# A change to a kernel

A Trainium2 kernel in raw Bass. Each change is traced through the code before it is run; then its result is given, and at the end why.

## The inputs

From the reference program:

~~~python
D_MODEL = 1024
BATCH = 1
SEQ = 256
DEPTH = 4
N_MIXERS = 3
HEAD_DIM = 64
RMS_EPS = 1e-6
NSA_HEADS = 16
NSA_GROUPS = 4
NSA_REP = NSA_HEADS // NSA_GROUPS
NSA_KV = NSA_GROUPS * HEAD_DIM
CMP_BLOCK = 32
CMP_STRIDE = 16
CMP_HIDDEN = 256
SLC_BLOCK = 64
SLC_TOPK = 16
WINDOW = 512
WIN_QBLOCK = 128
NSA_Q_CHUNK = 64
NSA_IN = NSA_HEADS * HEAD_DIM + 6 * NSA_KV + 3 * NSA_HEADS
NSA_SPLITS = [NSA_HEADS * HEAD_DIM + i * NSA_KV for i in range(7)]
MOBA_HEADS = 16
MOBA_BLOCK = 256
MOBA_TOPK = 3
MOBA_Q_CHUNK = 32
CONV_WIDTH = 3
D_FF = -(-8 * D_MODEL // (3 * 256)) * 256
DEPTH_2 = 2
GRID_W = 64
CTX_LEN = 256
Q_BLOCK = 128
ROPE_THETA = 10000.0
LN_EPS = 1e-5
D_FF_2 = 4 * D_MODEL
MLA_HEADS = 8
MLA_Q_RANK = 512
MLA_KV_RANK = 256
MLA_NOPE = 128
MLA_ROPE = 64
MLA_V = 128
NA_HEADS = 16
NA_HEAD_DIM = D_MODEL // NA_HEADS
NA_WIN_ROWS = 8
NA_WIN_COLS = 16
GQA_HEAD_DIM = 128
GQA_Q_HEADS = D_MODEL // GQA_HEAD_DIM
GQA_KV_HEADS = GQA_Q_HEADS // 4
def setup_inputs(seed=0):
    out = dict(first_inputs(seed))
    for name, value in second_inputs(seed + 1).items():
        if name != "x":
            out[name + "_2"] = value
    return out
def setup_inputs(seed=0):
    import zlib
    import numpy as np
    out = dict(_drawn_inputs(seed))
    spreads = {}
    factors = {'norm_final': 3.011,
     'nsa_cmp_pos_k': 6.396,
     'mla_q_norm_2': 8.0,
     'mla_kv_norm_2': 8.0,
     'na_b_qkv_2': 8.0,
     'na_rpb_2': 8.0}
    for name, (base, spread) in spreads.items():
        noise = np.random.default_rng([zlib.crc32(name.encode()), seed]).standard_normal(out[name].shape)
        drawn = base * np.exp(spread * noise) if base else spread * noise
        out[name] = __import__('jax').numpy.asarray(drawn.astype(out[name].dtype))
    for name, factor in factors.items():
        out[name] = (out[name] * factor).astype(out[name].dtype)
    return out
~~~

## The kernel

This version passes the check below. Parts that the changes do not touch are left out, as marked.

~~~python
from contextlib import ExitStack
import concourse.bass as bass
from concourse import mybir
from concourse.alu_op_type import AluOpType as ALU
import numpy as np
ACT = mybir.ActivationFunctionType
F32 = mybir.dt.float32
F32R = mybir.dt.float32r
AX_X = mybir.AxisListType.X
P = 128
D = 1024
S = 256
KD = D // P
HD = 64
GROUPS, REP, HEADS = 4, 4, 16
KV = GROUPS * HD
CMP_BLOCK, CMP_STRIDE, CMP_HIDDEN = 32, 16, 256
N_CMP = (S - CMP_BLOCK) // CMP_STRIDE + 1
CS = 16
# ... lines 20 to 32 left out
LAT = slice(S, 2 * S)
HALF_TURN = [i ^ 16 for i in range(32)]
CTX = slice(0, S)
ALL = slice(0, 2 * S)
TILES = 16
UC = TILES * P
# ... lines 39 to 54 left out
SLOTS = 3
# ... lines 56 to 107 left out
def program(nc, weights, small, x_t, c_rows, ctx_t, na_bias, na_bv, out_t):
    with ExitStack() as ctx:
        def sem(name):
            return ctx.enter_context(nc.semaphore(name))
        def sb(name, shape, dt=F32):
            return ctx.enter_context(nc.sbuf_tensor(name, shape, dt))
        w_hi = sb("w_hi", [P, SLOTS, UC], F32R)
        w_lo_at = nc.sbuf_base
        w_lo = sb("w_lo", [P, SLOTS, UC], F32R)
# ... lines 117 to 121 left out
        hid_hi, hid_lo = hid_both[:, 0], hid_both[:, 1]
# ... lines 123 to 127 left out
        qk = sb("qk", [P, 2 * KD, 2 * S])
        qk_r = nc.alloc_sbuf_tensor_at("qk_r", [P, 2 * KD, 2 * S], F32R, offset=qk_at)
        v_sb = sb("v_sb", [P, 4, D])
        pe_sb = sb("pe_sb", [P, 5, 2 * S])
        p_ring = sb("p_ring", [P, 3, 2 * S])
        t_at = nc.sbuf_base
        t_ring = sb("t_ring", [P, 2, 2 * S])
        t_ring_r = nc.alloc_sbuf_tensor_at("t_ring_r", [P, 2, 2 * S], F32R, offset=t_at)
        sm = sb("sm", [P, N_SMALL])
        mod = sb("mod", [P, MOD_TILES, 2])
        gate = sb("gate", [P, 2, 3 * HEADS])
        k_cmp = sb("k_cmp", [P, 2, 2 * CS])
        negmax = sb("negmax", [P, 4, 4])
        sums = sb("sums", [P, 4, 4])
        recip = sb("recip", [P, 4, 4])
# ... lines 143 to 148 stand in the diff
        ln_stat = sb("ln_stat", [P, 3, 4])
        low_stat = sb("low_stat", [P, 2, 4])
        cmp_max = sb("cmp_max", [P, 2 * HEADS])
        cmp_sum = sb("cmp_sum", [P, 2 * HEADS])
        q_sb, k_sb = qk[:, 0:KD], qk[:, KD:2 * KD]
        sq_sum = p_ring[:, 0, 0:S]
        ln_sum, ln_sq = p_ring[:, 2, :], p_ring[:, 1, :]
# ... lines 156 to 158 left out
        na_k_hi = [h[:, c:c + 2 * S] for h in (hid_hi, hid_lo) for c in (6 * 2 * S, 7 * 2 * S, 10 * 2 * S)]
        na_k_hi += [t_ring_r[:, j, :] for j in range(2)]
        ps = ctx.enter_context(nc.psum_tensor("ps", [P, 8, 512], F32))
# ... lines 162 to 168 left out
        CMP_SUM = (5, 6)
# ... lines 170 to 173 left out
        ident, ones = col("ident", 0, P), col("ones", 0, P)
        small_loaded, rest_loaded, x_loaded = sem("small_loaded"), sem("rest_loaded"), [sem("x_loaded0"), sem("x_loaded1")]
        landed = [sem(f"landed{i}") for i in range(SLOTS)]
        hi_split, lo_split = sem("hi_split"), sem("lo_split")
        unit_done = sem("unit_done")
        mid_ready = sem("mid_ready")
        taken = {r: sem(f"taken_{r}") for r in "ADE"}
        c_loaded, c_late_loaded, ada_landed = sem("c_loaded"), sem("c_late_loaded"), [sem("ada_landed0"), sem("ada_landed1")]
        ada_sum, c_late_ready = sem("ada_sum"), sem("c_late_ready")
        res_sq, res_acc, sum_done = sem("res_sq"), sem("res_acc"), sem("sum_done")
        std_ready = sem("std_ready")
        ln = {e: sem(f"ln_{e}") for e in ("pair", "shift", "squared", "added", "summed", "mean", "totals", "var", "std",
                                          "recip", "spread")}
        recip_ready, spread_done = sem("recip_ready"), sem("spread_done")
        centered, x_norm = sem("centered"), sem("x_norm")
        normed, norm_hi, operand = sem("normed"), sem("norm_hi"), sem("operand")
        hid_f, hid_h, hid_ready = sem("hid_f"), sem("hid_h"), sem("hid_ready")
        low_copied, gate_scaled, silu_done = sem("low_copied"), sem("gate_scaled"), sem("silu_done")
        dve_step, act_step = sem("dve_step"), sem("act_step")
        att = {n: {e: sem(f"{n}_{e}") for e in ("s_ready", "s_taken", "exp_done", "p_ready", "t_ready",
# ... lines 194 to 200 stand in the diff
        low = {e: sem(f"low_{e}") for e in ("squared", "totals", "std", "recip", "spread")}
        low_high = {e: sem(f"low_high_{e}") for e in "qk"}
        low_split = {e: sem(f"low_split_{e}") for e in "qk"}
        na_high = {e: sem(f"na_high_{e}") for e in "qk"}
        na_split = {e: sem(f"na_split_{e}") for e in "qk"}
        bias_loaded = [sem(f"bias_loaded{i}") for i in range(4)]
        plain_high, plain_ready, rows_ready = sem("plain_high"), sem("plain_ready"), sem("rows_ready")
        plain_scaled, plain_relu = sem("plain_scaled"), sem("plain_relu")
        bv_loaded, stored, x_final, x_shared = sem("bv_loaded"), sem("stored"), sem("x_final"), sem("x_shared")
# ... lines 210 to 214 left out
        def unit(cnt, rings, banks=None):
            u, made = cnt.next("unit"), []
            for j, ring in enumerate(rings):
# ... lines 218 to 232 left out
        def tail(cnt):
            units, made = [cnt.next("unit") for _ in range(2)], []
            for c in (CTX, LAT):
                for i, ring in enumerate("DA"):
                    for m in range(2):
                        p = cnt.next(ring)
                        ends = c == LAT and m == 1
# ... lines 240 to 244 left out
        def causal_pair(tile, q_tile, k_tile, v_of, first, last, gate_at=None, cmp=None):
# ... lines 246 to 323 left out
            return hid_f32[0][:, at + i % PAIR_SLOTS * w:at + (i % PAIR_SLOTS + 1) * w]
        def turned_slots(name):
            return MOBA_TURNED if name == "moba0" else PAIR_SLOTS
        def t_pair(name, i):
            w, slots = 2 * WIDTH[name], turned_slots(name)
            at = 0 if name == "na0" else FT * S - slots * w
            return hid_f32[1][:, at + i % slots * w:at + (i % slots + 1) * w]
        NEG_SCALE = {"nsa0": -HD ** -0.5, "nsa1": -HD ** -0.5, "moba0": -HD ** -0.5,
# ... lines 332 to 345 stand in the diff
        c_act = [X[:, KD // 2 * j:KD // 2 * (j + 1), CTX] for j in range(2)]
        ada_w = pe_sb[:, 1:5, :].rearrange("p (s a) n -> p s (a n)", s=2)
        p_cmp = k_sb[:, 6:8, :].rearrange("p a n -> p (a n)")
        cq_hi, cq_lo = (h[:, 0:QR * 2 * S].rearrange("p (k t) -> p k t", k=QR) for h in (hid_hi, hid_lo))
        ckv_hi, ckv_lo = (h[:, QR * 2 * S:(QR + KR) * 2 * S].rearrange("p (k t) -> p k t", k=KR) for h in (hid_hi, hid_lo))
        low_row = [p_ring[:, 1, :], p_ring[:, 2, :]]
        low_sq = [k_sb[:, 0, :], k_sb[:, 1, :]]
        turn_cos, turn_sin = k_sb[:, 2, 0:S], k_sb[:, 2, S:2 * S]
# ... lines 354 to 356 left out
        mlp_hi, mlp_lo = (h[:, 0:KD * 2 * S].rearrange("p (k t) -> p k t", k=KD) for h in (hid_hi, hid_lo))
        plain_hi, plain_lo = (h[:, 6 * S:6 * S + KD * PLAIN].rearrange("p (k t) -> p k t", k=KD) for h in (hid_hi, hid_lo))
        last_hi, last_lo = ([h[:, c:c + S] for c in [S * k for k in range(6)] + [20 * S, 21 * S]] for h in (hid_hi, hid_lo))
        mean_row = p_ring[:, 2, LAT]
        plain_out = [p_ring[:, j, LAT] for j in range(2)]
        by_hi, by_lo = (h[:, 0:KD * S].rearrange("p (k t) -> p k t", k=KD) for h in (hid_hi, hid_lo))
# ... lines 363 to 405 left out
        def _(pe):
            cnt = Counts()
            n = dict(tile=0, hid=0, ln=0, chain=0, squares=0, res=0, recip=0, unit=None, fresh=None)
            def mm(out, stationary, moving, start, stop):
                return nc.tensor.matmul(out, stationary, moving, start=start, stop=stop)
# ... lines 411 to 449 left out
            def tm(out, slot, cols, xs):
                for k, (xh, xl) in enumerate(xs):
                    c = cols(k)
                    weights_at(c)
                    mm(out, xh, w_hi[:, slot, c], k == 0, False)
                    mm(out, xl, w_hi[:, slot, c], False, False)
                    last = mm(out, xh, w_lo[:, slot, c], False, k == len(xs) - 1)
                return last
            def start_unit(rings):
                u, made = unit(cnt, rings)
                begin(u)
                return u, made
            def start_product(ring, p):
                wait(pe, taken[ring], p - 1)
            def fm_unit(rings, xs, tile_at=None, each=False, between=None):
                u, made = start_unit(rings)
                T = xs[0][0].shape[-1]
# ... lines 467 to 484 left out
            def value_part(last_unit, tiles, tokens):
                if not last_unit:
                    last_unit["unit"], last_unit["made"] = start_unit("D" * tiles)
                for tt in tokens:
                    bank, p, (ready, _) = last_unit["made"][tt]
                    start_product("D", p)
                    tm(ps[:, bank, 0:KV], last_unit["unit"] % SLOTS, lambda k: slice(k * KV, (k + 1) * KV), raw_tokens(tt)).then_inc(ready, 1)
            def tm_unit(xs_of, halves, width, ncols):
                u, made = start_unit("D" * len(halves))
                for (bank, p, (ready, _)), (tt, c0) in zip(made, halves):
                    start_product("D", p)
                    tm(ps[:, bank, 0:ncols], u % SLOTS, lambda k: slice(k * width + c0, k * width + c0 + ncols),
                       xs_of(tt)).then_inc(ready, 1)
# ... lines 498 to 532 left out
            def out_units(src, tile_ready, between=None, begun=0, many=4, first="D"):
                for i in range(begun, many):
                    fm_unit(2 * ("D" if i else first), src, None if i else lambda k: pe.wait_ge(tile_ready, k + 1), i == 0,
                            between if i == 1 else None)
            def shift_mean(T):
                pe.wait_ge(ln["pair"], n["ln"] + 1)
                mm(ps[:, STAT, 0:T], ones, ln_sum[:, 0:T], True, True).then_inc(ln["shift"], 1)
            def layer_mean(c, bank):
                pe.wait_ge(ln["summed"], n["chain"])
                mm(ps[:, bank, 0:c.stop - c.start], ones, ln_sum[:, c], True, True).then_inc(ln["mean"], 1)
# ... lines 543 to 584 left out
                        last = fm_tile(ps[:, q["bank"], 0:S], q["u"] % SLOTS, q["m"] * KD + k, xs[k], k == 0, k == KD - 1)
# ... lines 586 to 592 left out
            def attention(name, src, last_values):
# ... lines 594 to 605 left out
                            last = fm_tile(ps[:, bank, :], out["unit"] % SLOTS, j * KD + k, src[k], k == 0, k == KD - 1)
# ... lines 607 to 629 left out
                for i in range(N + 2):
                    if i == 1:
                        last_values()
                    if i < N:
                        wait(pe, a["s_taken"], 2 * i - 2)
                        both = items[2 * i:2 * i + 2]
# ... lines 636 to 698 left out
                            last = fm_tile(ps[:, bank, 0:S], out["unit"] % SLOTS, j * KD + k, src[k], k == 0, k == KD - 1)
# ... lines 700 to 723 left out
            WIDE = 4 * GROUPS * CS
            def wide(x, i):
                return x[:, i * GROUPS * CS:(i + 1) * GROUPS * CS].unsqueeze(1).to_broadcast([P, 4, GROUPS * CS])
            def raw_tokens(tt):
                return [(a_hi[:, k, tt * P:tt * P + P], a_lo[:, k, tt * P:tt * P + P]) for k in range(KD)]
            def run_nsa(j):
                operands()
                a = parts(a_hi, a_lo, CTX)
                fm_unit("AA", a, between=norm_at)
# ... lines 733 to 753 stand in the diff
                        compress(kv, h)
# ... lines 755 to 767 stand in the diff
                def gates(ks):
                    for k in ks:
                        xh, xl = a[k]
                        c = slice(c0 + k * 3 * HEADS, c0 + (k + 1) * 3 * HEADS)
                        weights_at(c)
                        out = ps[0:3 * HEADS, gb, 0:S]
                        mm(out, w_hi[:, u % SLOTS, c], xh, k == 0, False)
                        mm(out, w_hi[:, u % SLOTS, c], xl, False, False)
                        last = mm(out, w_lo[:, u % SLOTS, c], xh, False, k == KD - 1)
                    return last
                def compressed_values(groups):
                    for g in groups:
                        last = tm(ps[:, vb, g * HD:(g + 1) * HD], u % SLOTS, lambda m: slice(2 * P + m * HD, 2 * P + (m + 1) * HD),
                                  [(vg_hi[:, (m * GROUPS + g) * P:(m * GROUPS + g + 1) * P],
                                    vg_lo[:, (m * GROUPS + g) * P:(m * GROUPS + g + 1) * P]) for m in range(2)])
# ... lines 783 to 789 left out
                pe.wait_ge(nsa[j]["gelu_ready"], 1)
# ... lines 791 to 794 left out
                pe.wait_ge(nsa[j]["gelu_ready"], 2)
# ... lines 796 to 804 left out
                last.then_inc(nsa[j]["gates_t"], 1)
# ... lines 806 to 825 left out
                compressed_scores(1).then_inc(nsa[j]["cmp_scores"], 1)
                def beside(i):
                    if i == 0:
                        value_piece(0, 1)
                        pe.wait_ge(nsa[j]["cmp_added"], 4 * (j + 1))
                        pair_scores(f"nsa{j}", 1, PAIR_S[1])
                        value_piece(1, 0)
                    if i == 2:
                        pe.wait_ge(nsa[j]["gates"], j + 1)
                    if i == 3:
                        pe.wait_ge(nsa[j]["cmp_t_taken"], 2)
                        drained()
                def behind(i):
                    if i == 2:
                        turned = att[f"nsa{j}"]["t_taken"]
                        value_piece(1, 1)
                        pe.wait_ge(nsa[j]["cmp_p"], j + 1)
# ... lines 843 to 848 left out
                        last.then_inc(nsa[j]["cmp_t"], 1)
# ... lines 850 to 852 left out
            def run_moba(_):
# ... lines 854 to 886 left out
                def lower_values():
                    u, made = unit(cnt, "AA")
                    for tt, (_, p, (ready, _)) in enumerate(made):
                        value_part(u, 1, tt, p).then_inc(ready, 1)
# ... lines 891 to 1034 left out
            def run_mla(_):
# ... lines 1036 to 1050 left out
                def values(products):
                    for i in products:
                        tt, c0 = i // 2, 512 * (i % 2)
                        bank, p, (ready, _) = made[i]
                        start_product("D", p)
                        tm(ps[:, bank, :], u % SLOTS, lambda k: slice(k * D + c0, k * D + c0 + 512),
                           [(ckv_hi[:, k, tt * P:tt * P + P], ckv_lo[:, k, tt * P:tt * P + P]) for k in range(KR)]).then_inc(ready, 1)
# ... lines 1058 to 1141 left out
        def _(act):
            cnt = Counts()
            n = dict(std=0, sum=0, tile=0, normed=0, ln=0, chain=0, squares=0, norm=0, low=0, step=0)
            def step(ins):
                ins.then_inc(act_step, 1)
                n["step"] += 1
            def split(u):
                wait(act, landed[u % SLOTS], 16 * (u // SLOTS + 1))
                for c in halves(UNIT_WIDTHS[u]):
                    nc.scalar.copy(w_hi[:, u % SLOTS, c], raw(u, c)).then_inc(hi_split, 1)
            def split_half(u, j):
# ... lines 1153 to 1155 left out
                nc.scalar.copy(w_hi[:, u % SLOTS, c], raw(u, c)).then_inc(hi_split, 1)
            def ahead(u):
                if u + 2 < U:
                    split(u + 2)
            def next_unit(rings):
                return unit(cnt, rings)
# ... lines 1162 to 1168 left out
            def high_tile(dst, src):
# ... lines 1170 to 1172 left out
                nc.scalar.copy(dst, src).then_inc(norm_hi, 1)
# ... lines 1174 to 1180 left out
            def residual_tile(made, k, gain, ring="D"):
# ... lines 1182 to 1201 left out
            def layer_units(cols, T, layer, then=None, first="D"):
# ... lines 1203 to 1231 left out
                if then:
# ... lines 1233 to 1235 left out
                    nc.scalar.copy(r_row[:, :], ps[:, SPREAD, 0:T]).then_inc(rows_ready, 1)
# ... lines 1237 to 1291 left out
            def attention(name, last_value):
                a, items = att[name], ITEMS[name]
                N = len(items) // 2
                for i in range(N + 2):
# ... lines 1296 to 1305 left out
                    for x in range(2 * i - 4, 2 * i - 2):
                        if 0 <= x and items[x]["last"]:
                            act.wait_ge(a["pv_done"], x + 1)
                            t = items[x]["tile"]
                            nc.scalar.copy(a_hi[:, t, :], ps[:, MLA_O[t % 2], :]).then_inc(a["o_hi"], 1)
                    b = i - 1
                    if 0 <= b < N:
# ... lines 1313 to 1315 left out
                        nc.scalar.copy(t_ring[:, 0:2, :].rearrange("p e (n r c) -> p r (e n) c", r=2, c=HD), turned).then_inc(a["t_taken"], 1)
# ... lines 1317 to 1326 left out
            def pair_copy(name, b, banks):
# ... lines 1328 to 1331 left out
                nc.scalar.copy(t_pair(name, b).rearrange("p (n r c) -> p r n c", r=2, c=HD), turned).then_inc(att[name]["t_taken"], 1)
            def pair_high(name, b, banks):
                act.wait_ge(att[name]["pv_done"], b + 1)
                t = ITEMS[name][b]["tile"]
                nc.scalar.copy(a_hi[:, t, LAT], ps[:, banks[t % 2], 0:S]).then_inc(att[name]["o_hi"], 1)
# ... lines 1337 to 1354 left out
            def skip(rings, times=1):
                for _ in range(times):
                    u, _ = next_unit(rings)
                    ahead(u)
            def run_nsa(j):
# ... lines 1360 to 1373 left out
                        act.dma_start(c_act[h], c_rows[:, h].rearrange("p (a b) -> p a b", b=S)).then_inc(c_loaded, 16)
                skip("AA")
                skip("DD")
                act.wait_ge(taken["A"], cnt.n["A"])
                act.wait_ge(taken["D"], cnt.n["D"])
                q_spare = q_sb[:, :, S:2 * S].rearrange("p (a e) t -> p a e t", e=2)
                for e in range(2):
                    act.dma_start(q_spare[half(1 - e), :, e, :],
# ... lines 1382 to 1394 stand in the diff
                skip("AA")
# ... lines 1396 to 1408 stand in the diff
                for e in range(2):
                    for pair in range(2):
                        g = 2 * pair + e
                        ins = nc.scalar.copy(k_cmp[half(e), pair, e * CS:(e + 1) * CS], ps[half(e), bank, g * CS:(g + 1) * CS])
                ins.then_inc(taken["A"], 1)
                bank, p, (ready, count) = made[1]
                wait(act, ready, count)
                nc.scalar.copy(gates_t, ps[0:3 * HEADS, bank, 0:S]).then_inc(taken["A"], 1)
                ahead(u)
                act.wait_ge(s["gates_t"], j + 1)
                for tt in range(2):
                    ins = nc.scalar.activation(gate[:, tt, :], ps[:, GATE_BANK, tt * 3 * HEADS:(tt + 1) * 3 * HEADS], ACT.Sigmoid,
                                               scale=stat[:, tt:tt + 1])
# ... lines 1422 to 1439 left out
                def behind(i):
                    if i == 1:
                        window_values(1)
                        act.wait_ge(s["cmp_t"], j + 1)
                        for b in range(2):
                            nc.scalar.copy(v_sb[:, 2, b * 512:(b + 1) * 512], ps[:, PAIR_T[b], :]).then_inc(s["cmp_t_taken"], 1)
# ... lines 1446 to 1449 left out
            def run_moba(_):
                def exps(i):
                    pair_exps("moba0", i)
                def copy(i):
                    pair_copy("moba0", i, MOBA_T)
                def high(i):
# ... lines 1456 to 1494 left out
            def run_conv(_):
                skip("AD", KD)
                for i in range(4):
                    u, made = next_unit("DD")
                    for k in (2 * i, 2 * i + 1):
                        act.wait_ge(taken["D"], made[k % 2][1] + 1)
                        nc.scalar.copy(by_hi[:, k, :], conv_out[:, k, :]).then_inc(conv_hi, 1)
                    ahead(u)
                mixer_ends(col("norm_ffn", 2 * KD, KD), "A")
            def run_ffn(i):
# ... lines 1505 to 1508 left out
                def gate_up(j):
# ... lines 1510 to 1515 left out
                    nc.scalar.copy(low_slot, ps[:, at, S:2 * S]).then_inc(low_copied, 1)
# ... lines 1517 to 1521 left out
                    nc.scalar.copy(hid_hi[:, (h - h0) * S:(h - h0 + 1) * S], t_ring[:, h % 2, 0:S]).then_inc(hid_h, 1)
# ... lines 1523 to 1526 left out
                def down(k):
# ... lines 1528 to 1535 left out
                    nc.scalar.copy(down_low, ps[:, bank, S:2 * S]).then_inc(low_copied, 1)
# ... lines 1537 to 1571 left out
            def run_mla(_):
# ... lines 1573 to 1595 left out
                low_tiles(made, "D", cq_hi[:, 2:4, :], col("q_norm", 2, 2))
# ... lines 1597 to 1604 left out
                for i in range(2):
                    u, made = next_unit("AAAA")
                    for m in range(4):
                        act.wait_ge(taken["A"], made[m][1] + 1)
                        nc.scalar.copy(a_hi[:, 4 * i + m, :], q_sb[:, 4 * i + m, :]).then_inc(low_high["q"], 1)
# ... lines 1610 to 1614 left out
                for h in range(MLA_H):
                    act.wait_ge(taken["A"], made[h][1] + 1)
                    nc.scalar.copy(k_hi[:, h, :], k_sb[:, h, :]).then_inc(low_high["k"], 1)
                vu, made = next_unit("D" * 8)
                def value(i):
                    bank, p, (s_, count) = made[i]
                    tt, c = divmod(i, 2)
# ... lines 1622 to 1632 left out
            def run_mlp(i):
# ... lines 1634 to 1646 left out
                def plain_up(j):
                    u, _ = next_unit(PLAIN_RINGS[j])
                    ahead(u)
                    for m in range(2):
# ... lines 1651 to 1660 left out
                        nc.scalar.copy(last_hi[k], y).then_inc(hid_h, 1)
# ... lines 1662 to 1689 left out
            def run_na(_):
# ... lines 1691 to 1695 left out
                for i in range(4):
                    ring = "DAEA"[i]
                    u, made = next_unit(2 * ring)
                    for m in range(2):
# ... lines 1700 to 1703 left out
                        nc.scalar.activation(k_sb[:, k, :], ps[:, bank, :], ACT.Identity, bias=col("na_bk", k)).then_inc(taken[ring], 1)
# ... lines 1705 to 1735 left out
        def _(dve):
# ... lines 1737 to 1739 left out
            def step(ins):
                ins.then_inc(dve_step, 1)
                n["step"] += 1
            def sync():
                dve.wait_ge(dve_step, n["step"])
            def minus(out, a, b):
                return v.tensor_tensor(out, a, b.bitcast(F32), ALU.subtract)
            def split(u):
                for j, c in enumerate(halves(UNIT_WIDTHS[u])):
                    wait(dve, hi_split, 2 * u + j + 1)
                    minus(w_lo[:, u % SLOTS, c], raw(u, c), w_hi[:, u % SLOTS, c]).then_inc(lo_split, 1)
            def ahead(u):
                if u + 2 < U:
                    split(u + 2)
            def next_unit(rings):
                return unit(cnt, rings)
            def skip(rings, times=1):
                for _ in range(times):
                    u, _ = next_unit(rings)
                    ahead(u)
# ... lines 1760 to 1833 left out
            def layer_begins(res, cols, T, r0, first="D", split_ahead=True):
# ... lines 1835 to 1841 left out
                def shifted(k):
# ... lines 1843 to 1852 left out
                for q in range(2):
                    shifted(q).then_inc(centered, 1)
                dve.wait_ge(taken["D"], made[0][1] + 1)
                shifted(2).then_inc(centered, 1)
                residual(3, made[1])
                dve.wait_ge(taken["D"], made[1][1] + 1)
                shifted(3).then_inc(centered, 1)
# ... lines 1860 to 1881 left out
            def layer_units(res, cols, T, then=None, first="D"):
# ... lines 1883 to 1886 left out
                residual, shifted = layer_begins(res, cols, T, r0, first, False)
# ... lines 1888 to 1953 left out
            def split_half(u, j):
                wait(dve, hi_split, 2 * u + j + 1)
                c = halves(UNIT_WIDTHS[u])[j]
                minus(w_lo[:, u % SLOTS, c], raw(u, c), w_hi[:, u % SLOTS, c]).then_inc(lo_split, 1)
            def stream_layer(res, first="D"):
# ... lines 1959 to 1962 left out
                _, shifted = layer_begins(res, ALL, 2 * S, r0, first)
# ... lines 1964 to 1971 left out
                    v.scalar_tensor_tensor(x, ps[:, q["bank"], 0:S], mods(*res, q["k"], int(q["c"] == CTX)), x, ALU.mult, ALU.add
                                           ).then_inc(taken[q["ring"]], 1)
# ... lines 1974 to 1990 left out
                def low(k, s_):
# ... lines 1992 to 1994 left out
                    minus(a_lo[:, k, c], turn_slot[k % 2], a_hi[:, k, c]).then_inc(operand, 1)
# ... lines 1996 to 2071 left out
            def pair_normalize(name, b):
# ... lines 2073 to 2078 left out
                if g is not None:
                    sync()
                    both = recip[:, b % 4, :].rearrange("p (e r) -> p e r", e=2)
# ... lines 2082 to 2089 left out
            def pair_low(name, t, banks):
                dve.wait_ge(att[name]["o_hi"], t + 1)
                minus(a_lo[:, t, LAT], ps[:, banks[t % 2], 0:S], a_hi[:, t, LAT]).then_inc(att[name]["o_ready"], 1)
# ... lines 2093 to 2109 left out
            def attention(name):
# ... lines 2111 to 2113 left out
                for i in range(N + 2):
# ... lines 2115 to 2131 left out
                    for x in range(2 * i - 4, 2 * i - 2):
                        if 0 <= x and items[x]["last"]:
# ... lines 2134 to 2136 left out
                            minus(a_lo[:, t, :], ps[:, MLA_O[t % 2], :], a_hi[:, t, :]).then_inc(a["o_ready"], 1)
# ... lines 2138 to 2141 left out
            def evict_values(tokens, made, unit_col, width, add=None):
                for tt in tokens:
                    m = made[tt]
                    bank = ready(m)
                    dst = v_sb[:, tt, unit_col:unit_col + width]
                    if add is None:
                        ins = v.tensor_scalar(dst, ps[:, bank, 0:width], stat[:, tt:tt + 1], None, ALU.mult)
                    else:
                        ins = v.tensor_tensor(dst, ps[:, bank, 0:width], add, ALU.add)
                    ins.then_inc(taken["D"], 1)
            def run_nsa(j):
                s = nsa[j]
                if cnt.n["unit"] == 0:
                    gain = col("norm_mix", 0, KD)
                    step(v.memset(sq_sum, 0.0))
                    sync()
                    split(0)
                    for k in range(KD):
                        if k % (KD // 2) == 0:
                            dve.wait_ge(x_loaded[2 * k // KD], 16)
                        raw_low(k, gain)
                        add_square()
                    dve.wait_ge(rest_loaded, 16)
                    split(1)
                norm_row(inverted=j > 0)
                v_rep = [h.rearrange("p (m g r c) -> p m g r c", m=2, g=GROUPS, r=REP) for h in (vg_hi, vg_lo)]
                blocks = blk_f.rearrange("p (kv l g c) -> p kv l g c", kv=2, l=16, g=GROUPS)
                step(v.memset(blk_f.rearrange("p (n c) -> p n c", c=CS)[:, :, N_CMP:CS], 0.0))
                def add_positions(kv, shifted, pars=(0, 1)):
                    for par in pars:
                        pos = sm[half(par), SMALL["pos"].start + (j * 2 + kv) * 16:SMALL["pos"].start + (j * 2 + kv) * 16 + 16]
                        for pair in range(2):
                            e = 1 - par if shifted else par
                            g = 2 * pair + e
                            if shifted:
                                src = q_sb[half(par), kv * GROUPS + g, S:2 * S]
                            else:
                                src = k_sb[half(par), 4 + kv, pair * S:(pair + 1) * S]
                            src = src.rearrange("p (c o) -> p c o", o=CMP_STRIDE)
                            for late in range(2):
                                at = src[:, late:late + N_CMP, par:CMP_STRIDE:2].rearrange("p c l -> p l c")
                                ps_ = pos[:, late * 8:late * 8 + 8].unsqueeze(2).to_broadcast([HD, 8, N_CMP])
                                ins = v.tensor_tensor(blocks[half(par), kv, late * 8:late * 8 + 8, g, 0:N_CMP], at, ps_, ALU.add)
                    if pars[-1] == 1:
                        ins.then_inc(s["blocks"], 1)
# ... lines 2187 to 2195 stand in the diff
                    u, made = next_unit(2 * ring)
                    scaled(made[0], dst(0), ring)
                    between(u)
                    scaled(made[1], dst(1), ring)
                    ahead(u)
                def first_positions(kv):
                    dve.wait_ge(taken["AD"[kv]], before[kv] + 2)
                    add_positions(kv, False)
                def moved_positions(kv):
                    dve.wait_ge(s["shifted"], 32)
                    add_positions(kv, True)
# ... lines 2207 to 2222 left out
                skip("")
                ahead(scaled_unit(queries(3)))
                step(v.memset(vg_hi.bitcast(F32), 0.0))
                blocks_low(1)
                skip("")
                ahead(keys(0))
                step(v.memset(vg_lo.bitcast(F32), 0.0))
                skip("")
                ahead(keys(1))
                step(v.memset(p_cmp, 0.0))
                skip("")
                dve.wait_ge(s["blocks_ready"], 2)
# ... lines 2235 to 2250 stand in the diff
                sync()
                for m in range(2):
                    ins = minus(v_rep[1][:, m, :, :, 0:CS], rep[m], v_rep[0][:, m, :, :, 0:CS])
                ins.then_inc(s["gelu_ready"], 1)
                ahead(values_unit)
                ahead(u)
                v_blk = v_sb[:, 3, :].rearrange("p (g r d) -> p g r d", g=GROUPS, r=REP)
                bank = ready(made[2])
                for r in range(REP):
                    rows = slice(32 * r, 32 * r + 32)
                    ins = v.tensor_copy(v_blk[rows, :, r, :], ps[rows, bank, 0:KV].rearrange("p (g d) -> p g d", g=GROUPS))
                ins.then_inc(taken["D"], 1)
                pair_reduce(f"nsa{j}", 0, PAIR_S[0])
                dve.wait_ge(s["cmp_scores"], j + 1)
                rows3 = cmp_s.rearrange("p (n c) -> p n c", c=CS)
                for b in range(2):
                    mask = sm[:, SMALL["cmp_mask"].start + b * CS:SMALL["cmp_mask"].start + (b + 1) * CS]
# ... lines 2268 to 2279 left out
                def beside(i):
# ... lines 2281 to 2292 left out
                    v.tensor_tensor(p_cmp.rearrange("p (n c) -> p n c", c=32)[:, :, 0:CS], rows3,
                                    cmp_sum[:, :].unsqueeze(2).to_broadcast([P, 2 * HEADS, CS]), ALU.mult).then_inc(s["cmp_p"], 1)
# ... lines 2295 to 2352 left out
            def run_conv(_):
# ... lines 2354 to 2363 left out
                    v.tensor_tensor(conv_z[:, k, :], ps[:, bank, 0:S], c, ALU.mult).then_inc(taken["D"], 1)
# ... lines 2365 to 2378 left out
                def low(k):
                    dve.wait_ge(conv_hi, k + 1)
                    minus(by_lo[:, k, :], conv_out[:, k, :], by_hi[:, k, :]).then_inc(conv_ready, 1)
# ... lines 2382 to 2387 left out
                        v.tensor_tensor(y, ps[:, bank, 0:S], y, ALU.mult).then_inc(taken["D"], 1)
# ... lines 2389 to 2394 left out
            def run_ffn(i):
# ... lines 2396 to 2405 left out
                def gate_up(j):
                    u, made = unit(cnt, "AD", pair_banks(j))
                    h = cnt.next("hid")
                    both, y = gate_up_slot[j % 2], t_ring[:, h % 2, 0:S]
                    low_part()
                    v.tensor_tensor(both, ps[:, made[0][0]:made[1][0] + 1, 0:S], low_slot, ALU.add).then_inc(taken["A"], 1)
                    dve.wait_ge(taken["A"], made[0][1] + 1)
                    v.tensor_tensor(both[:, 0], both[:, 0], r_row[:, :], ALU.mult).then_inc(gate_scaled, 1)
# ... lines 2414 to 2416 left out
                    v.tensor_tensor(y, both[:, 0], both[:, 1], ALU.mult).then_inc(taken["D"], 1)
# ... lines 2418 to 2420 left out
                    minus(hid_lo[:, c], y, hid_hi[:, c]).then_inc(hid_ready, 1)
# ... lines 2422 to 2429 left out
                def down(k):
# ... lines 2431 to 2443 left out
                    v.tensor_tensor(x, x, total, ALU.add).then_inc(taken["D"], 1)
# ... lines 2445 to 2455 left out
                    if i == 3:
                        n["tile"] += 1
                        dve.wait_ge(norm_hi, n["tile"])
                        minus(a_lo[:, k, CTX], norm_slot[k % 2], a_hi[:, k, CTX]).then_inc(operand, 1)
# ... lines 2460 to 2463 left out
            def run_enter(_):
                norm_row()
                split(cnt.n["unit"] + 2)
                for k in range(KD + 1):
# ... lines 2468 to 2471 left out
                    if k >= 1:
                        n["tile"] += 1
                        dve.wait_ge(norm_hi, n["tile"])
                        minus(a_lo[:, k - 1, LAT], norm_slot[(k - 1) % 2], a_hi[:, k - 1, LAT]).then_inc(operand, 1)
# ... lines 2476 to 2483 left out
            def run_mla(_):
# ... lines 2485 to 2512 left out
                low_tiles(0, made, "D", cq_hi[:, 2:4, :], cq_lo[:, 2:4, :], col("q_norm", 2, 2))
# ... lines 2514 to 2529 left out
                def query_low(h):
                    dve.wait_ge(low_high["q"], h + 1)
                    minus(a_lo[:, h, :], q_sb[:, h, :], a_hi[:, h, :]).then_inc(low_split["q"], 1)
# ... lines 2533 to 2567 left out
                def key_low(h):
                    dve.wait_ge(low_high["k"], h + 1)
                    minus(k_lo[:, h, :], k_sb[:, h, :], k_hi[:, h, :]).then_inc(low_split["k"], 1)
                u, made = next_unit("A" * 8)
                for h in range(MLA_H):
                    bank = ready(made[h])
                    v.tensor_tensor(k_sb[:, h, :], ps[:, bank, :], low_row[1], ALU.mult).then_inc(taken["A"], 1)
# ... lines 2575 to 2583 left out
            def run_mlp(i):
# ... lines 2585 to 2590 left out
                def up(q, ring="A", split_ahead=True):
                    u, made = next_unit(2 * ring)
                    for m in range(2):
# ... lines 2594 to 2602 left out
                        minus(lo[k][:, 0:T], y, hi[k][:, 0:T]).then_inc(hid_ready, 1)
# ... lines 2604 to 2607 left out
                def hidden_low(k):
                    r, h = cnt.next("relu"), cnt.next("hid")
                    dve.wait_ge(hid_h, h + 1)
                    minus(last_lo[k], t_ring[:, r % 2, CTX], last_hi[k]).then_inc(hid_ready, 1)
# ... lines 2612 to 2637 left out
                def modulated_low(k):
                    n["tile"] += 1
                    dve.wait_ge(norm_hi, n["tile"])
                    minus(a_lo[:, k, LAT], plain_out[k % 2], a_hi[:, k, LAT]).then_inc(operand, 1)
# ... lines 2642 to 2702 left out
            def run_na(_):
# ... lines 2704 to 2706 left out
                for i in range(4):
# ... lines 2708 to 2711 left out
                    for m in range(2):
# ... lines 2713 to 2715 left out
                        minus(k_lo[:, k, :], k_sb[:, k, :], na_k_hi[k]).then_inc(na_split["k"], 1)
                for i in range(4):
                    u, made = next_unit("AA")
                    ahead(u)
                    for m in range(2):
# ... lines 2721 to 2723 left out
                        minus(na_q_lo[:, k, :], q_sb[:, k, LAT], na_q_hi[:, k, :]).then_inc(na_split["q"], 1)
# ... lines 2725 to 2870 left out
    for at, (kind, _) in enumerate(STREAM):
# ... lines 2872 to 2889 left out
~~~

## The check

Each version is built for the chip and then run in the instruction-level simulator with its race detector on. The run must end, and the outputs must be finite and agree with the reference within bounds. A version can fail by a data race, a semaphore race, a deadlock, NaN or inf, wrong values, a read of memory that it has not written, or a refusal by the build. The simulator fills memory that was never written with NaN and refuses most reads of bytes that still belong to an earlier tile.

## Change 1, to the kernel above

~~~diff
--- before.py
+++ after.py
@@ -143,6 +143,7 @@
         mod_g, mod_b = sb("mod_g", [P, KD, 2]), sb("mod_b", [P, KD, 2])
         alpha_g, alpha_b = sb("alpha_g", [P, KD]), sb("alpha_b", [P, KD])
         spare = sb("spare", [P, 1])
+        fold = sb("fold", [P, P // 2])
         stat = sb("stat", [P, S // P])
         r_row = sb("r_row", [P, S])
         plain_gb = sb("plain_gb", [P, 2, 2])
@@ -194,7 +195,7 @@
                                                 "t_taken", "pv_done", "o_hi", "o_ready")}
                for n in ("nsa0", "nsa1", "moba0", "mla0", "na0")}
         nsa_once = {e: sem(e) for e in ("gelu_t", "gates_t", "gates", "cmp_scores", "cmp_added", "cmp_shifted", "cmp_exp", "cmp_p", "cmp_t")}
-        nsa = [{e: sem(f"{e}{j}") for e in ("shifted", "blocks", "blocks_hi", "blocks_ready", "gelu", "gelu_ready", "cmp_t_taken")} | nsa_once
+        nsa = [{e: sem(f"{e}{j}") for e in ("shifted", "blocks", "blocks_hi", "blocks_ready", "gelu_raw", "gelu", "gelu_ready", "cmp_t_taken")} | nsa_once
                for j in range(2)]
         conv_hi, conv_ready = sem("conv_hi"), sem("conv_ready")
         ctx_loaded, rope_ready, mods_ready = sem("ctx_loaded"), sem("rope_ready"), sem("mods_ready")
@@ -332,14 +333,16 @@
                      "mla0": -float(np.float32((NOPE + ROPE) ** -0.5)), "na0": -1.0}
         blk_f = v_sb[:, 2:4, :].rearrange("p a n -> p (a n)")
         NB = 2 * 16 * GROUPS * CS
-        blk_hi, blk_lo = hid_hi[:, 0:NB], hid_lo[:, 0:NB]
-        kg_hi = hid_hi[:, NB:NB + 2 * GROUPS * CS]
-        kg_lo = hid_lo[:, NB:NB + 2 * GROUPS * CS]
-        G0 = NB + 2 * GROUPS * CS
+        blk_n = blk_f.rearrange("p (n c) -> p n c", c=GROUPS * CS)
+        blk = hid_hi[:, 0:2 * NB]
+        blk_hi, blk_lo = (blk.rearrange("p (n x c) -> p n x c", x=2, c=GROUPS * CS)[:, :, x, :] for x in range(2))
+        kg_hi, kg_lo = (hid_lo[:, x * 2 * GROUPS * CS:(x + 1) * 2 * GROUPS * CS] for x in range(2))
+        G0 = 4 * GROUPS * CS
         GN = 2 * GROUPS * REP * 32
-        vg_hi, vg_lo = hid_hi[:, G0:G0 + GN], hid_lo[:, G0:G0 + GN]
+        vg_hi, vg_lo = (hid_lo[:, G0 + x * GN:G0 + (x + 1) * GN] for x in range(2))
         cmp_s = pe_sb[:, 0, :]
-        gel = k_sb[0:GROUPS * CS, 4, 0:2 * CMP_HIDDEN]
+        gel_raw = k_sb[:, 4, 0:2 * CMP_HIDDEN]
+        gel = k_sb[:, 5, 0:4 * GROUPS * CS]
         GEL_BANK = 4
         GATE_BANK = 5
         gates_t = t_ring[0:3 * HEADS, 0, 0:S]
@@ -733,21 +736,36 @@
                 fm_unit("DD", a)
                 for _ in range(3):
                     fm_unit("AA", a)
+                N = GROUPS * CS
                 def values_unit():
-                    tm_unit(raw_tokens, [(0, 0), (1, 0)], KV, KV)
-                N = GROUPS * CS
+                    u, made = start_unit("DD")
+                    for tt, (bank, p, (ready, _)) in enumerate(made):
+                        start_product("D", p)
+                        tm(ps[:, bank, 0:KV], u % SLOTS, lambda k: slice(k * KV, (k + 1) * KV), raw_tokens(tt)).then_inc(ready, 1)
+                        if tt == 0:
+                            folded()
+                def folded():
+                    pe.wait_ge(nsa[j]["gelu_raw"], 2)
+                    for kv in range(2):
+                        for m in range(2):
+                            c = kv * CMP_HIDDEN + m * P
+                            last = mm(ps[:, GEL_BANK, (2 * kv + m) * N:(2 * kv + m + 1) * N], gel_raw[:, c:c + P], fold[:, :], True, True)
+                    last.then_inc(nsa[j]["gelu_t"], 1)
                 def compress(kv, h):
                     u, _ = unit(cnt, "")
                     begin(u)
                     pe.wait_ge(nsa[j]["blocks_ready"], kv + 1)
                     for l in range(8):
-                        at = slice((kv * 16 + h * 8 + l) * N, (kv * 16 + h * 8 + l + 1) * N)
+                        at = (kv * 16 + h * 8 + l) * 2 * N
                         c = slice(l * CMP_HIDDEN, (l + 1) * CMP_HIDDEN)
                         weights_at(c)
-                        out = ps[0:N, CMP_SUM[kv], 0:CMP_HIDDEN]
-                        mm(out, blk_hi[:, at], w_hi[:, u % SLOTS, c], h == 0 and l == 0, False)
-                        mm(out, blk_lo[:, at], w_hi[:, u % SLOTS, c], False, False)
-                        last = mm(out, blk_hi[:, at], w_lo[:, u % SLOTS, c], False, h == 1 and l == 7)
+                        both, high = ps[:, CMP_SUM[kv], 0:CMP_HIDDEN], ps[0:N, CMP_SUM[kv], 0:CMP_HIDDEN]
+                        ends = h == 1 and l == 7
+                        if not ends:
+                            mm(both, blk[:, at:at + 2 * N], w_hi[:, u % SLOTS, c], h == 0 and l == 0, False)
+                        last = nc.tensor.matmul(high, blk[:, at:at + N], w_lo[:, u % SLOTS, c], start=False, stop=False, skip_group_check=True)
+                        if ends:
+                            last = mm(both, blk[:, at:at + 2 * N], w_hi[:, u % SLOTS, c], False, True)
                     last.then_inc(unit_done, 1)
                 for kv in range(2):
                     for h in range(2):
@@ -755,13 +773,6 @@
                         if (kv, h) != (1, 1):
                             fm_unit("AA", a)
                 values_unit()
-                pe.wait_ge(nsa[j]["gelu"], 2)
-                for kv in range(2):
-                    for m in range(2):
-                        c = kv * CMP_HIDDEN + m * P
-                        last = nc.tensor.transpose(ps[:, GEL_BANK, (2 * kv + m) * N:(2 * kv + m + 1) * N], gel[:, c:c + P],
-                                                   ident[0:N, 0:N])
-                last.then_inc(nsa[j]["gelu_t"], 1)
                 u, [(kb, kp, (k_ready, _)), (gb, gp, (g_ready, _)), (vb, vp, (v_ready, _))] = start_unit("AAD")
                 c0 = 2 * P + 2 * HD
                 start_product("A", gp)
@@ -1382,13 +1393,12 @@
                                   k_sb[half(e), 4:6, :].rearrange("p a (b t) -> p (a b) t", b=2)).then_inc(s["shifted"], 16)
                 skip("AA", 2)
                 def blocks_high(kv):
-                    c = slice(kv * NB // 2, (kv + 1) * NB // 2)
                     act.wait_ge(s["blocks"], kv + 3)
-                    nc.scalar.copy(blk_hi[:, c], blk_f[:, c]).then_inc(s["blocks_hi"], 1)
-                def gelu(kv, u):
+                    nc.scalar.copy(blk_hi[:, 16 * kv:16 * kv + 16, :], blk_n[:, 16 * kv:16 * kv + 16, :]).then_inc(s["blocks_hi"], 1)
+                def sums_out(kv, u):
                     act.wait_ge(unit_done, u + 1)
-                    nc.scalar.activation(gel[:, kv * CMP_HIDDEN:(kv + 1) * CMP_HIDDEN], ps[0:GROUPS * CS, CMP_SUM[kv], 0:CMP_HIDDEN],
-                                         ACT.Gelu_apprx_tanh).then_inc(s["gelu"], 1)
+                    nc.scalar.copy(gel_raw[:, kv * CMP_HIDDEN:(kv + 1) * CMP_HIDDEN], ps[:, CMP_SUM[kv], 0:CMP_HIDDEN]
+                                   ).then_inc(s["gelu_raw"], 1)
                 blocks_high(0)
                 skip("AA")
                 skip("")
@@ -1396,13 +1406,16 @@
                 blocks_high(1)
                 skip("")
                 skip("AA")
-                gelu(0, cnt.n["unit"] - 2)
+                sums_out(0, cnt.n["unit"] - 2)
                 skip("")
                 skip("AA")
                 u, _ = next_unit("")
-                gelu(1, u)
+                sums_out(1, u)
                 ahead(u)
-                skip("DD")
+                u, _ = next_unit("DD")
+                act.wait_ge(s["gelu_t"], j + 1)
+                nc.scalar.activation(gel, ps[:, GEL_BANK, 0:4 * GROUPS * CS], ACT.Gelu_apprx_tanh).then_inc(s["gelu"], 1)
+                ahead(u)
                 u, made = next_unit("AAD")
                 bank, p, (ready, count) = made[0]
                 wait(act, ready, count)
@@ -2187,9 +2200,9 @@
                 def keys(br):
                     return scaled_unit(lambda pair: k_sb[:, 2 * br + pair, 0:S])
                 def blocks_low(kv):
-                    c = slice(kv * NB // 2, (kv + 1) * NB // 2)
+                    c = slice(16 * kv, 16 * kv + 16)
                     dve.wait_ge(s["blocks_hi"], kv + 1)
-                    minus(blk_lo[:, c], blk_f[:, c], blk_hi[:, c]).then_inc(s["blocks_ready"], 1)
+                    minus(blk_lo[:, c, :], blk_n[:, c, :], blk_hi[:, c, :]).then_inc(s["blocks_ready"], 1)
                 def compressed(kv):
                     return lambda pair: k_sb[:, 4 + kv, pair * S:(pair + 1) * S]
                 def unit_around(dst, between, ring="A"):
@@ -2235,16 +2248,17 @@
                 step(v.memset(v_sb[:, 3, :], 0.0))
                 if j == 0:
                     step(v.memset(k_cmp[:, :, :], 0.0))
+                    step(v.tensor_tensor(fold[:, :], ident[:, 0:P // 2], ident[:, P // 2:P], ALU.add))
                 values_unit, made = next_unit("DD")
                 evict_values(range(2), made, 0, KV)
                 u, made = next_unit("AAD")
                 N = GROUPS * CS
-                dve.wait_ge(s["gelu_t"], j + 1)
-                k_gel = ps[:, GEL_BANK, 0:2 * N]
+                dve.wait_ge(s["gelu"], 1)
+                k_gel = gel[:, 0:2 * N]
                 step(v.tensor_copy(kg_hi, k_gel))
                 sync()
                 minus(kg_lo, k_gel, kg_hi).then_inc(s["gelu_ready"], 1)
-                rep = [ps[:, GEL_BANK, (2 + m) * N:(3 + m) * N].rearrange("p (g c) -> p g c", g=GROUPS).unsqueeze(2)
+                rep = [gel[:, (2 + m) * N:(3 + m) * N].rearrange("p (g c) -> p g c", g=GROUPS).unsqueeze(2)
                        .to_broadcast([P, GROUPS, REP, CS]) for m in range(2)]
                 for m in range(2):
                     step(v.tensor_copy(v_rep[0][:, m, :, :, 0:CS], rep[m]))
~~~

### Trace

1. The hunks in order:
- `fold`: a new SBUF tensor [128, 64] F32, 256 bytes per partition.
- Semaphores: `gelu_raw` is added for each j, so two more.
- Views: `blk` covers `hid_hi[:, 0:2 * NB]`, with high and low halves interleaved by 64 columns. `kg_*` and `vg_*` move into `hid_lo`. `gel_raw` is `k_sb[:, 4]` and `gel` is `k_sb[:, 5]`.
- PE: `values_unit` calls `folded()` after token tile 0. `compress` writes 128 partitions of `CMP_SUM[kv]`. The transposes and the PE wait on `gelu` are removed.
- ACT: `sums_out` copies the sums and increments `gelu_raw`. The Gelu follows `gelu_t`.
- DVE `blocks_low`: strided slices of 16 groups.
- DVE tail: `fold` is computed when j == 0, and `gel` is read from SBUF after `gelu`.

2. Space and views. NB = 2·16·4·16 = 2048, so `blk` takes columns 0 to 4095 of `hid_hi`. GN = 2·4·4·32 = 1024 and G0 = 256, so `hid_lo` is used up to 2304. `last_hi` uses `hid` columns up to 22·256 = 5632, so both fit. The growth of 256 bytes is small, and the full space total cannot be formed from the printed lines.

3. Does the interleave index correctly? `blk_n` is [P, 32, 64], and group kv·16+l holds positions 2l and 2l+1. `at = (kv*16+h*8+l)*2*N` steps 128 columns. First trip kv=0,h=0,l=0: at=0. Middle kv=0,h=1,l=3: at=11·128=1408. Last kv=1,h=1,l=7: at=31·128=3968, ending at 4096. The first N columns are the high half and the next N the low half. This closes.

4. Does `compress` accumulate properly? The first matmul, `both` with start true, covers 128 partitions and columns 0:256. The Trainium skill's PSUM page says that such a write clears the bank's bits and sets those of its columns. `high` then adds on partitions 0:64 with start false, and the last `both` has stop true. Rows 0:64 hold hi·w_hi + hi·w_lo, and rows 64:128 hold lo·w_hi. Their sum equals the old three products. This closes.

5. Is the fold arithmetically right? `fold[p, n] = ident[p, n] + ident[p, 64+n]`, so it is one where p mod 64 = n. `mm(out, gel_raw[:, c:c+P], fold)` gives out[f, n] = raw[n, f] + raw[64+n, f]: a transpose and a sum in one. Four outputs of 64 columns fill columns 0:256 of bank 4. Each start clears bits, not data, and no group there accumulates later. Correct provided that `fold` holds its value.

6. Who writes `gel_raw` and `gel`? `sums_out(0)` writes `k_sb[:, 4]`, which the position adds and the shift DMA read earlier. The blocks were ready before compression: PE waits on `blocks_ready`, which follows DVE's `wait_ge(s["shifted"], 32)` and the adds, and ACT waits on `unit_done`. `gel` in `k_sb[:, 5]` is written after `gelu_t`, which follows both compressions. `p_cmp` is `k_sb[:, 6:8]`, disjoint. DVE reads `gel` after `dve.wait_ge(s["gelu"], 1)`, and the per-j semaphore makes 1 the right count. This closes.

7. Can the new chain deadlock? Call the values unit V. PE does token 0, then waits `gelu_raw` 2. ACT reaches `sums_out(1)` on `unit_done` of V-1, with no wait on V. PE then increments `gelu_t`, ACT runs the Gelu and `ahead(V)`, and DVE evicts both tokens and waits `gelu`. Weights for V were split at `ahead(V-2)`, and those for V+1 at `ahead(V-1)`, before ACT's new wait. No cycle appears in the printed lines.

8. Who writes `fold` before PE reads it? DVE, with `step(v.tensor_tensor(fold[:, :], ident[:, 0:P // 2], ident[:, P // 2:P], ALU.add))`, increments only `dve_step`. In DVE order this stands after `ahead(keys(1))`, the `p_cmp` memset, `skip("")`, `dve.wait_ge(s["blocks_ready"], 2)` and two memsets, just before `values_unit, made = next_unit("DD")`.
PE's read in `folded()` follows `pe.wait_ge(nsa[j]["gelu_raw"], 2)`. That increment comes from ACT's copy, and its own wait is `act.wait_ge(unit_done, u + 1)`, which PE itself raises. That chain contains no DVE instruction after the fold.

9. Does another PE wait cover it? Take the candidates.
- `blocks_ready` 2: raised by `blocks_low(1)`, well before the fold.
- `lo_split` for V: DVE's `ahead(u)` splits u+2, so V is split in `ahead(keys(1))`, two units ahead and before the fold. The last `skip("")` splits V+1, also before the fold.
- `start_product("D", p)`: waits for `p - 1`, which for the first product of V is met by old evictions. DVE's next `taken["D"]` increment, after the fold, comes in `evict_values`, and it would have to be required before `folded()`. It is not.
- `gelu_ready`, which DVE raises after the fold, is waited on by PE only in the following unit.

The bodies of `begin` and `weights_at` are left out. Their visible role is the unit's weights, and DVE's splits for V precede the fold.

10. Could ACT's order help? `ahead(u)` on ACT waits `landed`, which concerns the weight DMAs. `sums_out` has no wait on `dve_step`. The skill's big-picture page says that engines run in parallel and synchronize only through semaphores. So in nsa0 the DVE write of `fold` and the four PE reads are unordered. The other memsets at this point, such as that of `k_cmp`, reach their users through `gelu_ready`; the fold's consumer comes before that signal. For j=1 the write is long past.

11. Remaining places. Bank 5 is both `CMP_SUM[0]` and the gate bank: the gates are issued after `folded()`, so both `sums_out` reads are complete. The earlier holders of bank 4 rest on ring tables that are left out. The DVE operands `ident` halves and `fold` start at partition 0, so no quadrant mismatch arises. `minus(kg_lo, k_gel, kg_hi)` follows `sync()`.

12. Weighing: arithmetic, indexing and the new waits close. The unordered `fold` write against PE's read remains. On timing the DVE write may well land first, and then values would be right, but the race detector judges ordering. If PE ran first, it would read unwritten bytes; the same missing edge is the cause. The only escape is an unseen wait in `begin` or `weights_at` covering later DVE work. The forecast is a data race on `fold`.

Verdict before the run: it fails with a data race (chance of passing: 14 in 100).

### Result

The version read memory that it had not written, or went out of bounds.

~~~text
RuntimeError: Attempt to read data for sbuf tensor fold (id: 35) accessed memory that's uninitialized
~~~

## Trying a fix

Steps 8 to 10 found this fault. The message names `fold`, id 35: the PE read of `fold[:, :]` in `folded()` met bytes that DVE's `v.tensor_tensor(fold[:, :], ...)` had not yet written, because `gelu_raw` 2 does not follow that write.

~~~diff
--- before.py
+++ after.py
@@ -2237,4 +2237,6 @@
                 ahead(scaled_unit(queries(3)))
                 step(v.memset(vg_hi.bitcast(F32), 0.0))
+                if j == 0:
+                    step(v.tensor_tensor(fold[:, :], ident[:, 0:P // 2], ident[:, P // 2:P], ALU.add))
                 blocks_low(1)
                 skip("")
@@ -2249,5 +2251,4 @@
                 if j == 0:
                     step(v.memset(k_cmp[:, :, :], 0.0))
-                    step(v.tensor_tensor(fold[:, :], ident[:, 0:P // 2], ident[:, P // 2:P], ALU.add))
                 values_unit, made = next_unit("DD")
                 evict_values(range(2), made, 0, KV)
~~~

The sum now stands before `blocks_low(1)` in DVE order. Its last instruction raises `blocks_ready` to 2, and PE waits for that in `compress(1, 0)`, ahead of `folded()`. The count of steps is unchanged, no wait is added and no space is used. The `ident` load must already be covered there, which is likely after `rest_loaded`. The remaining risk is a second fault in the new `hid_lo` or `k_sb` placements, whose other users are partly left out. Chance of passing: 80 in 100.

The patched version passed the check.

The run confirms that the early write of `fold` serves its readers and that no second fault stops the check. It was not run on a chip. The patch cures the fault: no wait is added and the change is kept whole. It only does one DVE step earlier, before `blocks_low(1)`. That the load of `ident` is covered there by `rest_loaded` was a guess at left-out lines, and the pass does not show which wait covers it.

## Why change 1 failed

The deciding rule comes from the check: a version can fail by a read of memory that it has not written. The Trainium skill's big-picture page gives the ordering half, that engines synchronize only through semaphores.

Before the change the transposes took `ident[0:N, 0:N]` as their second operand, a constant that comes with the small inputs and that DVE does not build. PE needed nothing from DVE's tail there. On a chip the unpatched version could multiply by stale SBUF contents (not run).

The trace in hindsight. Steps 8 to 10 found the missing order on `fold`, but step 12 drew the wrong outcome: "On timing the DVE write may well land first". No timing was traced. Step 9 had the needed fact in hand, "The last `skip("")` splits V+1, also before the fold", and used it only to ask whether PE waits for that split. It never asked what DVE waits for there.

The printed lines answer it. DVE's `split` has `wait(dve, hi_split, 2 * u + j + 1)`, and ACT makes that increment in the `ahead(u)` printed after `sums_out(1, u)`. Thus DVE is held behind `gelu_raw` reaching 2, plus ACT's weight copies, two subtractions and two memsets, while PE has at most one token tile to finish, apart from any wait in the left-out bodies of `begin` and `weights_at`. Step 10's remark that `sums_out` has no wait on `dve_step` was right, but the reverse dependency was missed. An unwritten read was then the likelier first stop. The patched version takes the write out of that late stretch. The index counts of steps 2, 3 and 5 recount correctly.

To carry over. When a change adds a constant built on one engine and read on another, follow both engines' waits back from the write and the read: the reader needs a wait on something that is ordered after the write. Where that is missing and the writer waits on something issued after the reader's signal, the read probably comes first: the simulator then most likely reports an uninitialized read if the bytes were never written before, and, unless they still belong to an earlier tile, a race or old values are to be expected if they were.
